# A change to a kernel

A Trainium2 kernel in Tile. Each change is traced through the code before it is run; then its result is given, and at the end why.

## The inputs

From the reference program:

~~~python
D_MODEL = 1024
BATCH = 1
SEQ = 256
DEPTH = 2
GRID_W = 64
CTX_LEN = 256
N_HEADS_A = 4
HEAD_DIM_A = 64
V_DIM_A = 2 * HEAD_DIM_A
ATTN_WIDTH = N_HEADS_A * V_DIM_A
SSM_WIDTH = D_MODEL // 2
SSM_GROUP = 16
SSM_GROUPS = SSM_WIDTH // SSM_GROUP
SSM_STATE = 64
D_FF = 4 * D_MODEL
Q_COLS = N_HEADS_A * 2 * HEAD_DIM_A
K_COLS = N_HEADS_A * 2 * HEAD_DIM_A
V_COLS = ATTN_WIDTH
U_COLS = SSM_WIDTH
G_COLS = 2 * D_MODEL
IN_SPLITS = (Q_COLS, Q_COLS + K_COLS, Q_COLS + K_COLS + V_COLS, Q_COLS + K_COLS + V_COLS + U_COLS)
IN_COLS = Q_COLS + K_COLS + V_COLS + U_COLS + G_COLS
Q_BLOCK = 128
ROPE_BASE = 10000.0
ROPE_AXIS_DIM = HEAD_DIM_A // 2
N_FREQ = ROPE_AXIS_DIM // 2
NORM_EPS = 1e-6
kernel_name = "hybrid_diffattn_s5_dit_trunk"
_drawn_inputs = setup_inputs
def setup_inputs(seed: int = 0) -> dict:
    key = jax.random.key(seed)
    ks = iter(jax.random.split(key, 40))
    def nrm(shape, std):
        return jax.random.normal(next(ks), shape, jnp.float32) * std
    D, G, P, Hg = D_MODEL, SSM_GROUPS, SSM_STATE, SSM_GROUP
    log_lo, log_hi = math.log(1e-3), math.log(1e-1)
    return {
        "x": nrm((BATCH, SEQ, D), 1.0),
        "c": nrm((BATCH, D), 1.0),
        "ctx": nrm((BATCH, CTX_LEN, D), 1.0),
        "c_ctx": nrm((D,), 1.0),
        "ada_w": nrm((DEPTH, D, 6 * D), 0.5 * D ** -0.5),
        "ada_b": nrm((DEPTH, 6 * D), 0.02),
        "norm_g": 1.0 + nrm((DEPTH, 4, D), 0.02),
        "w_in": nrm((DEPTH, D, IN_COLS), D ** -0.5),
        "gate_b": nrm((DEPTH, G_COLS), 0.02),
        "lam_qk": nrm((DEPTH, 4, HEAD_DIM_A), 0.1),
        "subln_g": 1.0 + nrm((DEPTH, V_DIM_A), 0.02),
        "w_br_a": nrm((DEPTH, ATTN_WIDTH, D), ATTN_WIDTH ** -0.5),
        "ssm_a_re": -0.5 * jnp.exp(nrm((DEPTH, 2, G, P), 0.05)),
        "ssm_a_im": jnp.pi * jnp.arange(P, dtype=jnp.float32) + nrm((DEPTH, 2, G, P), 0.01),
        "ssm_b_re": nrm((DEPTH, 2, G, P, Hg), (2 * Hg) ** -0.5),
        "ssm_b_im": nrm((DEPTH, 2, G, P, Hg), (2 * Hg) ** -0.5),
        "ssm_c_re": nrm((DEPTH, 2, G, Hg, P), (2 * P) ** -0.5),
        "ssm_c_im": nrm((DEPTH, 2, G, Hg, P), (2 * P) ** -0.5),
        "ssm_log_dt": log_lo + (log_hi - log_lo) * jax.random.uniform(next(ks), (DEPTH, 2, G), jnp.float32),
        "ssm_d": nrm((DEPTH, SSM_WIDTH), 0.5),
        "w_glu": nrm((DEPTH, SSM_WIDTH, SSM_WIDTH), SSM_WIDTH ** -0.5),
        "b_glu": nrm((DEPTH, SSM_WIDTH), 0.02),
        "w_br_s": nrm((DEPTH, SSM_WIDTH, D), SSM_WIDTH ** -0.5),
        "w_out": nrm((DEPTH, D, D), D ** -0.5),
        "w_mlp1": nrm((DEPTH, D, D_FF), D ** -0.5),
        "b_mlp1": nrm((DEPTH, D_FF), 0.02),
        "w_mlp2": nrm((DEPTH, D_FF, D), D_FF ** -0.5),
        "b_mlp2": nrm((DEPTH, D), 0.02),
    }
def setup_inputs(seed=0):
    import zlib
    import numpy as np
    out = dict(_drawn_inputs(seed))
    spreads = {}
    factors = {'norm_g': 3.332,
     'gate_b': 8.0,
     'lam_qk': 3.576,
     'subln_g': 6.556,
     'ssm_a_re': 200.0,
     'ssm_a_im': 23.504,
     'ssm_b_re': 131.056,
     'ssm_b_im': 123.104,
     'ssm_c_re': 131.616,
     'ssm_c_im': 126.752,
     'ssm_log_dt': 81.392,
     'w_glu': 3.566,
     'b_glu': 45.636,
     'b_mlp1': 6.52,
     'b_mlp2': 29.528}
    for name, (base, spread) in spreads.items():
        noise = np.random.default_rng([zlib.crc32(name.encode()), seed]).standard_normal(out[name].shape)
        drawn = base * np.exp(spread * noise) if base else spread * noise
        out[name] = jnp.asarray(drawn.astype(out[name].dtype))
    for name, factor in factors.items():
        out[name] = (out[name] * factor).astype(out[name].dtype)
    return out
~~~

## The kernel

This version passes the check below. Parts that the changes do not touch are left out, as marked.

~~~python
import math
from contextlib import ExitStack
import numpy as np
import concourse.bass as bass
import concourse.tile as tile
from concourse import mybir
F32 = mybir.dt.float32
F32R = mybir.dt.float32r
BF = mybir.dt.bfloat16
I32 = mybir.dt.int32
AF = mybir.ActivationFunctionType
OP = mybir.AluOpType
AX = mybir.AxisListType
D = 1024
DEPTH = 2
GRID_W = 64
NTOK = 256
NH = 4
NG = 32
HG = 16
NSTATE = 64
T = 8
NCH = NTOK // T
EPS = 1e-6
NUNIT = 114
U_U, U_K, U_V, U_Q, U_GA, U_GLU, U_GS, U_OUT, U_MLP = 0, 4, 8, 12, 16, 28, 30, 42, 50
V_GATE, V_B1, V_BGLU, V_D, V_SUB, NVEC = 0, 16, 48, 52, 56, 57
MAGIC = 12582912.0
def trunk(tc, I, out):
    nc = tc.nc
    ctx = ExitStack()
    with ctx:
        P = lambda name, bufs, **k: ctx.enter_context(tc.tile_pool(name=name, bufs=bufs, **k))
        const = P("const", 1)
        act = P("act", 15)
        rawp = P("raw", 3)
        wp = P("w", 4)
        xp = P("xp", 3)
        mid = P("mid", 6)
        rowp = P("row", 3)
        small = P("small", 6)
        scn = P("scn", 2)
        perl = P("perl", 2)
        chk = P("chk", 1)
        dram = P("dram", 1, space=bass.MemoryType.DRAM)
        pa_ = P("pa", 4, space=bass.MemoryType.PSUM)
        pb_ = P("pb", 2, space=bass.MemoryType.PSUM)
        pc_ = P("pc", 2, space=bass.MemoryType.PSUM)
        V, A, G, PE, S = nc.vector, nc.scalar, nc.gpsimd, nc.tensor, nc.sync
        def shaped(t, shape):
            n = 1
            for s in shape:
                n *= s
            v = t[:, :n]
            if len(shape) == 1:
                return v
            names = "abcde"[:len(shape)]
            return v.rearrange("p (" + " ".join(names) + ") -> p " + " ".join(names),
                               **{c: s for c, s in zip(names, shape)})
        def slot(shape, dt=F32, name="a"):
            return shaped(act.tile([128, 2048], dt, name=name, tag="a"), shape)
        def m2(n=512, dt=F32, name="m"):
            return mid.tile([128, 512], dt, name=name, tag="m")[:, :n]
        def xtile(name="x"):
            return xp.tile([128, 1024], F32, name=name, tag="x")
        def bank(name="mm"):
            return pa_.tile([128, 512], F32, name=name, tag="mm")
        def bbank(name="bb"):
            return pb_.tile([128, 512], F32, name=name, tag="bb")
        def tbank(name="tr"):
            return pc_.tile([128, 512], F32, name=name, tag="tr")
        def f(ap):
            return ap.bitcast(F32)
        def split(hi, lo, src):
            A.activation(hi, src, AF.Copy)
            V.tensor_tensor(lo, src, f(hi), op=OP.subtract)
        def mm3(ps, sh, sl, mh, ml, first, last):
            PE.matmul(ps, sh, mh, start=first, stop=False)
            PE.matmul(ps, sh, ml, start=False, stop=False)
            PE.matmul(ps, sl, mh, start=False, stop=last)
        order = []
        for L in range(DEPTH):
            order += [(L, i) for i in range(U_U, U_V)] + [(L, i) for i in range(U_Q, U_GA)]
            order += [(L, i) for i in range(U_V, U_Q)]
# ... lines 85 to 94 left out
                if g < 7:
                    seq += [U_MLP + 8 * g + 8 + 2 + i for i in range(2)]
            order[mo:] = [(L, i) for i in seq]
        ready = {}
        pos = [0]
        def prefetch(n):
            while pos[0] < len(order) and len(ready) < n:
                L, i = order[pos[0]]
                pos[0] += 1
                raw = rawp.tile([128, 1024], F32, name="raw", tag="raw")
                S.dma_start(out=raw, in_=I["wts"][L, i])
                hi = wp.tile([128, 1024], F32R, name="whi", tag="whi")
                lo = wp.tile([128, 1024], F32R, name="wlo", tag="wlo")
                split(hi, lo, raw)
                ready[L, i] = (hi, lo)
        def unit(L, i, ahead=2):
            prefetch(1)
            assert (L, i) in ready, ((L, i), list(ready))
            u = ready.pop((L, i))
            prefetch(ahead)
            return u
        def uview(u, a):
            return [t.rearrange("p (a c) -> p a c", a=a) for t in u]
        cc = const.tile([128, 8, 2], F32, name="cc")
        S.dma_start(out=cc, in_=I["cc"])
        ident = const.tile([128, 128], F32, name="ident")
        rope = const.tile([128, 2, 256], F32, name="rope")
        vecs = [perl.tile([128, NVEC], F32, name="vec") for L in range(DEPTH)]
        junk = const.tile([128, 512], BF, name="junk")
        def sumsq(src, ss):
            A.activation(junk[:, :src.shape[-1]], src, AF.Square, accum_out=ss)
        def rsq(v, n):
            R = small.tile([128, 6, 4], F32, name="rsq")
# ... lines 128 to 131 left out
            for i in range(3):
                if n == 1:
                    V.tensor_scalar(t, h, y, y, op0=OP.mult, op1=OP.mult)
                else:
                    V.tensor_tensor(t, y, y, op=OP.mult)
                    V.tensor_tensor(t, t, h, op=OP.mult)
# ... lines 138 to 141 left out
        def rms2(srcs):
            ss = small.tile([128, 4], F32, name="ss", tag="ss")
            sumsq(srcs[0], ss[:, 0:1])
            V.tensor_scalar(ss[:, 2:3], ss[:, 0:1], 1.0 / D, EPS, op0=OP.mult, op1=OP.add)
            sumsq(srcs[1], ss[:, 1:2])
            V.scalar_tensor_tensor(ss[:, 3:4], ss[:, 1:2], 1.0 / D, ss[:, 2:3], op0=OP.mult, op1=OP.add)
            return rsq(ss[:, 3:4], 1)
        cs = const.tile([128, 8, 32], F32, name="cs")
        V.memset(cs, 0.0)
        th = small.tile([128, 8, 2], F32, name="thc")
        A.activation(th, cc, AF.Tanh, scale=0.5)
        V.tensor_scalar(th, th, 0.5, 0.5, op0=OP.mult, op1=OP.add)
        V.tensor_tensor(cs[:, :, 0:2], cc, th, op=OP.mult)
        mods, rows = {}, {}
        def ada_gen(L, g):
            ps = bank("ada")
            for k in range(8):
                for jp in range(2):
                    raw = rawp.tile([128, 1024], F32, name="raw", tag="raw")
                    S.dma_start(out=raw, in_=I["ada_w"][L, k * 128:(k + 1) * 128,
                                                       g * 2048 + jp * 1024:g * 2048 + (jp + 1) * 1024])
                    for jj in range(2):
                        j = 2 * jp + jj
                        PE.matmul(ps[32 * j:32 * j + 32, :], cs[:, k, :], raw[:, jj * 512:(jj + 1) * 512],
                                  start=(k == 0), stop=(k == 7))
                yield
            ab = m2(name="ab")
            gr = m2(name="gr")
            S.dma_start(out=ab, in_=I["adab"][L, :, g])
            S.dma_start(out=gr, in_=I["grow"][L, :, g])
            R = rowp.tile([128, 512], F32, name="row", tag="row")
            V.tensor_tensor(R, ps, ab, op=OP.add)
            lo, hi = slice(0, 64), slice(64, 128)
            if g == 0:
                V.scalar_tensor_tensor(R[hi], R[hi], 1.0, gr[hi], op0=OP.add, op1=OP.mult)
            elif g == 1:
                V.tensor_tensor(R[lo], R[lo], gr[lo], op=OP.mult)
            else:
                V.scalar_tensor_tensor(R[lo], R[lo], 1.0, gr[lo], op0=OP.add, op1=OP.mult)
                V.tensor_tensor(R[hi], R[hi], gr[hi], op=OP.mult)
            pt = tbank("modt")
            for cb in range(4):
                PE.transpose(pt[:, cb * 128:(cb + 1) * 128], R[:, cb * 128:(cb + 1) * 128], ident)
            mt = perl.tile([128, 4, 4, 2], F32, name=f"mod{g}")
            V.tensor_copy(mt, pt.rearrange("p (cb j w) -> p j cb w", cb=4, j=4)[:, :, :, 0:2])
            mods[L, g] = mt.rearrange("p j cb v -> p (j cb) v")
            rows[L, g] = R
            yield
        def gate_rep(L, which, vs):
            R, j0 = (rows[L, 1], 0) if which == 0 else (rows[L, 2], 2)
            gg = slot([2, 1024], name="gg")
            for v in vs:
                for j in range(2):
                    ps = tbank("ggp")
                    r = 32 * (j0 + j) + v
                    PE.matmul(ps, ident[:, r:r + 1].to_broadcast([128, 128]), R, start=True, stop=True)
                    A.activation(gg[:, v, j * 512:(j + 1) * 512], ps, AF.Copy)
            return gg
        ssmt = {}
        def vt(n, eng, o, a, b, op):
            eng.tensor_tensor(o, a, b, op=op)
        def ssm_params(L):
            tb = slot([2048], name="sq")
            q = tb[:, 0:960].rearrange("p (n g) -> p n g", g=32)
            S.dma_start(out=q[:, 0:3], in_=I["sa"][L])
            cnt = [3]
            def new():
                cnt[0] += 1
                return q[:, cnt[0] - 1]
            def ts(o, a, s1, s2, o0, o1):
                V.tensor_scalar(o, a, s1, s2, op0=o0, op1=o1)
            def stt(o, a, s, b, o0, o1):
                V.scalar_tensor_tensor(o, a, s, b, op0=o0, op1=o1)
            def tt(o, a, b, op):
                V.tensor_tensor(o, a, b, op=op)
            MU, AD, SU = OP.mult, OP.add, OP.subtract
# ... lines 218 to 220 left out
            def exp_(x, e, em1):
# ... lines 222 to 231 left out
                stt(e, t3, 1.0, s, AD, MU)
                if em1 is not None:
                    tt(t4, t3, s, MU)
                    ts(em1, s, -1.0, None, AD, OP.bypass)
# ... lines 236 to 244 left out
            c1 = 6.28125
            c2 = float(np.round((2 * math.pi - c1) * 2 ** 21) / 2 ** 21)
            c3 = 2 * math.pi - c1 - c2
            ts(t0, phi, 1.0 / (2 * math.pi), MAGIC, MU, AD)
# ... lines 249 to 274 left out
            ts(Lr[:, 1], lm, 1.0, None, AD, OP.bypass)
            den, wr, wi = new(), new(), new()
            tt(t0, re, re, MU)
            tt(t1, im, im, MU)
# ... lines 279 to 282 left out
            tt(t0, t0, t1, AD)
            tt(wr, t0, den, MU)
            tt(t0, Li[:, 1], re, MU)
            tt(t1, lm, im, MU)
            tt(t0, t0, t1, SU)
            tt(wi, t0, den, MU)
            for n in (1, 2, 4):
                w = q[:, 22:22 + n]
                w2 = q[:, 26:26 + n]
                br = Lr[:, n:n + 1].to_broadcast([128, n, 32])
                bi = Li[:, n:n + 1].to_broadcast([128, n, 32])
                xr, xi = Lr[:, 1:1 + n], Li[:, 1:1 + n]
                yr, yi = Lr[:, n + 1:2 * n + 1], Li[:, n + 1:2 * n + 1]
                tt(w, xr, br, MU)
                tt(w2, xi, bi, MU)
                tt(yr, w, w2, SU)
                tt(w, xr, bi, MU)
                tt(w2, xi, br, MU)
                tt(yi, w, w2, AD)
            pcs = slot([640], name="pc")
            pc = pcs[:, 0:512].rearrange("p (r k g) -> p r k g", r=2, k=8)
            pw_ = pcs[:, 512:640].rearrange("p (n g) -> p n g", n=4)
            for r, LL in ((0, Lr), (1, Li)):
                V.tensor_copy(pc[0:64, r], LL[0:64, 0:8])
                V.tensor_copy(pc[64:128, r], LL[64:128, 0:8][:, ::-1])
            ar = perl.tile([128, 2, 2, 32], F32, name="ar")
            V.tensor_copy(ar[:, 0], Lr[:, 8:9].to_broadcast([128, 2, 32]))
            V.tensor_copy(ar[:, 1, 0], Li[:, 8])
            V.tensor_scalar(ar[:, 1, 1], Li[:, 8], -1.0, None, op0=MU)
            for n, src in enumerate((wr, wi, Lr[:, 1], Li[:, 1])):
                V.tensor_copy(pw_[:, n], src)
            ssmt[L] = dict(pc=pc, ar=ar, wr=pw_[:, 0], wi=pw_[:, 1], lr=pw_[:, 2], li=pw_[:, 3])
            ssmt[L]["et"] = [dram.tile([128, 8, 2, 128], F32, name=f"et{L}_{c}") for c in range(4)]
            ssmt[L]["cl"] = [dram.tile([128, 8, 2, 128], F32, name=f"cl{L}_{c}") for c in range(4)]
            ssmt[L]["kd"] = dram.tile([16, 32, 240], F32, name=f"kd{L}")
            yield
        def cmul(o, pr, pi, br, bi, n, engs, sign, shape):
            t = xtile("cm").rearrange("p (g s h) -> p g s h", g=shape[0], s=shape[1])
            e1, e2 = engs
            e1.tensor_tensor(o, pr, br, op=OP.mult)
            e2.tensor_tensor(t, pi, bi, op=OP.mult)
            e1.tensor_tensor(o, o, t, op=sign)
        def ssm_chunk(L, c):
            z = ssmt[L]
            g8 = slice(8 * c, 8 * c + 8)
            bc = chk.tile([128, 2, 8, 16], F32, name="bch")
            cch = chk.tile([128, 2, 8, 16], F32, name="cch")
            S.dma_start(out=bc, in_=I["sb"][L, :, :, g8])
            S.dma_start(out=cch, in_=I["sc"][L, :, :, g8])
            b2 = chk.tile([128, 2, 9, 16], F32, name="b2")
            b3 = chk.tile([128, 2, 8, 16], F32, name="b3")
            V.memset(b2[:, :, 8], 0.0)
            sh = [128, 8, 16]
            def bcast(a):
                return a[:, g8][:, :, None].to_broadcast(sh)
            t = m2(128, name="t").rearrange("p (g h) -> p g h", g=8)
            wr, wi, lr, li = (bcast(z[n]) for n in ("wr", "wi", "lr", "li"))
            br, bi = b2[:, 0, 0:8], b2[:, 1, 0:8]
            V.tensor_tensor(br, bc[:, 0], wr, op=OP.mult)
            V.tensor_tensor(t, bc[:, 1], wi, op=OP.mult)
            V.tensor_tensor(br, br, t, op=OP.subtract)
            V.tensor_tensor(bi, bc[:, 1], wr, op=OP.mult)
            V.tensor_tensor(t, bc[:, 0], wi, op=OP.mult)
            V.scalar_tensor_tensor(bi, bi, -1.0, t, op0=OP.mult, op1=OP.subtract)
            V.tensor_tensor(b3[:, 0], br, lr, op=OP.mult)
            V.tensor_tensor(t, bi, li, op=OP.mult)
            V.tensor_tensor(b3[:, 0], b3[:, 0], t, op=OP.add)
            V.tensor_tensor(b3[:, 1], bi, lr, op=OP.mult)
            V.tensor_tensor(t, br, li, op=OP.mult)
            V.tensor_tensor(b3[:, 1], b3[:, 1], t, op=OP.subtract)
            E = slot([2, 8, 128], name="E")
            pcg = z["pc"][:, :, :, g8]
            full = [128, 8, 8, 16]
            def pw(r, rev):
                a = pcg[:, r]
                if rev:
                    a = a[:, ::-1]
                return a.rearrange("p s g -> p g s")[:, :, :, None].to_broadcast(full)
            def hb(a):
                return a[:, :, None, :].to_broadcast(full)
            Ev = E.rearrange("p r g (s h) -> p r g s h", s=8)
            cmul(Ev[:, 0], pw(0, True), pw(1, True), hb(b3[:, 0]), hb(b3[:, 1]), 0, (V, V), OP.add, (8, 8))
            cmul(Ev[:, 1], pw(0, True), pw(1, True), hb(b3[:, 1]), hb(b3[:, 0]), 0, (G, V), OP.subtract, (8, 8))
            yield
            C = slot([8, 2, 128], name="CL")
            Cv = C.rearrange("p g r (s h) -> p g r s h", s=8)
            cmul(Cv[:, :, 0], pw(0, False), pw(1, False), hb(cch[:, 0]), hb(cch[:, 1]), 0, (V, V), OP.subtract, (8, 8))
            cmul(Cv[:, :, 1], pw(0, False), pw(1, False), hb(cch[:, 1]), hb(cch[:, 0]), 0, (G, V), OP.add, (8, 8))
            S.dma_start(out=z["cl"][c], in_=C)
            yield
            ET = slot([8, 2, 128], name="ET")
            for gp in range(4):
                pt = tbank("ett")
                for gi in range(2):
                    for r in range(2):
                        o = (gi * 2 + r) * 128
                        PE.transpose(pt[:, o:o + 128], E[:, r, 2 * gp + gi, :], ident)
                A.activation(ET[:, 2 * gp:2 * gp + 2].rearrange("p g r s -> p (g r s)"), pt, AF.Copy)
            S.dma_start(out=z["et"][c], in_=ET)
# ... lines 382 to 390 left out
                        PE.matmul(o, b2f[ro, r, gi * 16:gi * 16 + 32], C[ro, gi, r, :],
                                  start=(r == 0), stop=(r == 1), tile_position=(64 * d, 32 * j))
            kt = m2(480, name="kt").rearrange("p (g n) -> p g n", g=2)
            pf, pb_ = (p[:, 0:256].rearrange("p (g n) -> p g n", g=2) for p in pks)
            V.tensor_copy(kt[:, :, 0:128], pb_)
            V.tensor_tensor(kt[:, :, 112:128], kt[:, :, 112:128], pf[:, :, 0:16], op=OP.add)
            V.tensor_copy(kt[:, :, 128:240], pf[:, :, 16:128])
            for j in range(4):
                S.dma_start(out=z["kd"][:, 8 * c + j:8 * c + j + 5:4], in_=kt[32 * j:32 * j + 16])
            yield
        def hstore(nt, name):
            per = 2048 // nt
            tl = [slot([per, nt], F32R, name=name) for _ in range(8 // per)]
            def get(k, n=1):
                t = tl[k // per]
                return t[:, k % per:k % per + n] if n > 1 else t[:, k % per]
            return get
        def norm_r(xt):
            return rms2([xt[:, 0:512], xt[:, 512:1024]])
        def norm_h(xt, r, v, modA, modS, hh, hl, col):
            for q in range(2):
                xn = m2(name="xn")
                V.tensor_scalar(xn, xt[:, q * 512:(q + 1) * 512], r, None, op0=OP.mult)
                pt = tbank("ht")
                for j in range(4):
                    PE.transpose(pt[:, j * 128:(j + 1) * 128], xn[:, j * 128:(j + 1) * 128], ident)
                hf = m2(name="hf")
                for j in range(4):
                    k = 4 * q + j
                    sl = slice(j * 128, (j + 1) * 128)
                    if j % 2:
                        A.activation(hf[:, sl], pt[:, sl], AF.Identity, scale=modA[:, k, v:v + 1],
                                     bias=modS[:, k, v:v + 1])
                    else:
                        V.tensor_scalar(hf[:, sl], pt[:, sl], modA[:, k, v:v + 1], modS[:, k, v:v + 1],
                                        op0=OP.mult, op1=OP.add)
                hf3 = hf.rearrange("p (j t) -> p j t", j=4)
                split(hh(4 * q, 4)[:, :, col:col + 128], hl(4 * q, 4)[:, :, col:col + 128], hf3)
        def resid(src, xt, gg, v, eng):
            r = rms2(src)
            for hf in range(2):
                sl = slice(hf * 512, (hf + 1) * 512)
                t = m2(name="rt")
                eng[hf].tensor_tensor(t, src[hf], gg[:, v, sl], op=OP.mult)
                V.scalar_tensor_tensor(xt[:, sl], t, r, xt[:, sl], op0=OP.mult, op1=OP.add)
        bgq = []
        def pump(n=1):
            for _ in range(n):
                while bgq:
                    try:
                        next(bgq[0])
                        break
                    except StopIteration:
                        bgq.pop(0)
                else:
                    return
        def run(g):
            for _ in g:
                pass
        def step(g, n):
            for _ in range(n):
                if next(g, "end") == "end":
                    return
        ag = ada_gen(0, 0)
        xs = [I["x"][t * 128:(t + 1) * 128] for t in range(4)]
        step(ag, 3)
        S.dma_start(out=ident, in_=I["ident"])
        par = ssm_params(0)
        step(par, 1)
        xt = []
        for t in range(4):
            step(ag, 1)
        S.dma_start(out=rope, in_=I["rope"])
        for L in range(DEPTH):
            S.dma_start(out=vecs[L], in_=I["vec"][L])
        run(par)
        run(ag)
        hh, hl = hstore(512, "hh"), hstore(512, "hl")
        for t in range(4):
            x = xtile()
            S.dma_start(out=x, in_=xs[t])
            r = norm_r(x)
            norm_h(x, r, 1 if t < 2 else 0, mods[0, 0][:, 8:16], mods[0, 0][:, 0:8], hh, hl, t * 128)
        prefetch(2)
        for c in range(3):
            run(ssm_chunk(0, c))
        for L in range(DEPTH):
            last = L == DEPTH - 1
            li = 0.8 - 0.6 * math.exp(-0.3 * L)
            vec = vecs[L]
            z = ssmt[L]
            tiles = [2, 3] if last else [0, 1, 2, 3]
            ntl = len(tiles)
            nt = 256 if last else 512
            t0 = tiles[0]
            lc0 = 256 if last else 0
            if last:
                hh, hl = hh1, hl1
            hv = perl.tile([128, 21], F32, name="hv")
            V.tensor_scalar(hv[:, 0:16], vec[:, V_GATE:V_GATE + 16], 0.5, None, op0=OP.mult)
            V.tensor_scalar(hv[:, 16:20], vec[:, V_BGLU:V_BGLU + 4], 0.5, None, op0=OP.mult)
            V.tensor_scalar(hv[:, 20:21], vec[:, V_SUB:V_SUB + 1], 1.0 - li, None, op0=OP.mult)
            lq = m2(256, name="lamqk")
            S.dma_start(out=lq, in_=I["lamqk"][L:L + 1].to_broadcast([128, 256]))
            lq = lq.rearrange("p (a d) -> p a d", a=4)
            ls = small.tile([128, 4], F32, name="ls", tag="ss")
# ... lines 497 to 499 left out
            A.activation(ls[:, 0:2], ls[:, 0:2], AF.Exp)
            V.tensor_tensor(ls[:, 2:3], ls[:, 1:2], ls[:, 0:1], op=OP.subtract)
            nlam = perl.tile([128, 1], F32, name="nlam")
            V.tensor_scalar(nlam, ls[:, 2:3], -li, None, op0=OP.add)
            def proj(u, mh, ml, c0, n, kn=8, b=0, name="pj", ps=None, bk=bank, o0=0):
                if ps is None:
                    ps = bk(name)
                wh, wl = uview(u, 8)
                for k in range(kn):
                    mm3(ps[:, o0:o0 + n], wh[:, b * kn + k], wl[:, b * kn + k], mh(k)[:, c0:c0 + n],
                        ml(k)[:, c0:c0 + n], k == 0, k == kn - 1)
                return ps
            def halves(units, mh, ml, name):
                us = [unit(L, i, 4 - len(units)) for i in units]
                pss = [bank(name) for _ in units]
                for c0 in (0, 256):
                    for u, ps in zip(us, pss):
                        proj(u, mh, ml, c0, 256, ps=ps, o0=c0)
                return pss
            if L == 0:
                bgq.append(ssm_chunk(0, 3))
                bgq.append(ada_gen(0, 1))
                bgq.append(ada_gen(0, 2))
            uT = slot([4, 512], name="uT")
            ud = dram.tile([512, 512], F32, name=f"ud{L}")
            pss = halves([U_U + b for b in range(4)], hh, hl, "u")
            for b in range(4):
                A.activation(uT[:, b].rearrange("p (s e c) -> p e s c", s=8, e=2),
                             pss[b].rearrange("p (e s c) -> p e s c", e=2, s=8), AF.Copy)
                A.dma_start(out=ud[b * 128:(b + 1) * 128], in_=uT[:, b])
            U = slot([32, 64], name="U")
            udv = ud.rearrange("(g h) (s c) -> s h g c", h=16, s=8)
            for s in range(8):
                (A if s % 2 else S).dma_start(out=U[16 * s:16 * s + 16], in_=udv[s])
            def rope_(dst, ps, n, scale):
                A.activation(dst, ps[:, :n], AF.Copy, scale=scale)
                lt = dst[:, n - 256:n]
                sh = m2(256, name="sh")
                V.stream_shuffle(sh, lt, [(i + 16) % 32 for i in range(32)])
                G.tensor_tensor(sh, sh, rope[:, 1], op=OP.mult)
                V.tensor_tensor(lt, lt, rope[:, 0], op=OP.mult)
                V.tensor_tensor(lt, lt, sh, op=OP.add)
            kT = slot([4, 512], name="kT")
            for b in range(4):
                ps = proj(unit(L, U_K + b), hh, hl, 0, 512, name="k")
                rope_(kT[:, b], ps, 512, 1.0)
                pump(2)
            Vt = [slot([32, 2, 32], name="Vt") for _ in range(2)]
            Ur = U.rearrange("p g (e c) -> p g e c", e=2)[:, :, :, ::-1]
            def vgen():
                for c in range(4):
                    ET = slot([8, 2, 128], name="ETl")
                    S.dma_start(out=ET, in_=z["et"][c])
                    for g4 in range(2):
                        ps = bbank("V")
                        pv = ps.rearrange("p (g r i) -> p g r i", g=4, r=2)
                        for gi in range(4):
                            g = 8 * c + 4 * g4 + gi
                            for r in range(2):
                                e = ET[:, 4 * g4 + gi, r]
                                PE.matmul(pv[0:64, gi, r], e[:, 0:64], U[:, g], start=True, stop=True)
                                PE.matmul(pv[64:128, gi, r], e[:, 64:128], Ur[:, g], start=True, stop=True)
                        gs = slice(8 * c + 4 * g4, 8 * c + 4 * g4 + 4)
                        for e in range(2):
                            A.activation(Vt[e][:, :, :, gs].rearrange("p i r g -> p g r i"),
                                         pv[:, :, :, 32 * e:32 * e + 32], AF.Copy)
                        yield
            vg = vgen()
            qT = slot([4, nt], name="qT")
            for b in range(4):
                ps = proj(unit(L, U_Q + b), hh, hl, lc0, nt, name="q")
                rope_(qT[:, b], ps, nt, 0.125)
                step(vg, 2)
                pump()
            def scan():
                for i in range(1, 63):
                    cur, prev = Vt[i // 32][:, i % 32], Vt[(i - 1) // 32][:, (i - 1) % 32]
                    s1 = scn.tile([128, 2, 32], F32, name="s1")
                    s2 = scn.tile([128, 2, 32], F32, name="s2")
                    V.tensor_tensor(s1, prev, z["ar"][:, 0], op=OP.mult)
                    V.tensor_tensor(s2, prev[:, ::-1], z["ar"][:, 1], op=OP.mult)
                    V.tensor_tensor(cur, cur, s1, op=OP.add)
                    V.tensor_tensor(cur, cur, s2, op=OP.add)
                    yield
            vb = [bank("v") for _ in range(4)]
            Vk = slot([4, 512], name="Vk")
            sc = scan()
            for uu in range(4):
                wh, wl = uview(unit(L, U_V + uu), 2)
                for kk in range(2):
                    k = 2 * uu + kk
                    for t in range(4):
                        c = slice(t * 128, t * 128 + 128)
                        mm3(vb[t], hh(k)[:, c], hl(k)[:, c], wh[:, kk], wl[:, kk], k == 0, k == 7)
                step(sc, 10)
                pump()
            for t in range(4):
                A.activation(Vk[:, t], vb[t], AF.Copy)
            def segtiles():
                if not last:
                    yield 0, 256
                    yield 1, 256
                yield 2, 512
                yield 3, 512
            oh, ol = slot([4, nt], F32R, name="oh"), slot([4, nt], F32R, name="ol")
            def att1(t, nk, h):
                qc = (t - t0) * 128
                mx = small.tile([128, 2], F32, name="mx", tag="mx")
                lsum = small.tile([128, 2], F32, name="lsum", tag="lsum")
# ... lines 609 to 622 left out
            def att2(t, nk, h, p, po):
                pt = tbank("pdt")
                nkt = nk // 128
                for j in range(nkt):
                    PE.transpose(pt[:, j * 128:(j + 1) * 128], p[:, j * 128:(j + 1) * 128], ident)
                pd = m2(nk, name="pdT")
                A.activation(pd, pt[:, :nk], AF.Copy)
                for j in range(nkt):
                    PE.matmul(po[:, h * 128:(h + 1) * 128], pd[:, j * 128:(j + 1) * 128],
                              Vk[:, j, h * 128:(h + 1) * 128], start=(j == 0), stop=(j == nkt - 1))
            def att3(t, po):
                qc = (t - t0) * 128
                ss = small.tile([128, 4], F32, name="sso", tag="ss")
# ... lines 636 to 669 left out
            def m1(k):
                return m1s[k // per][:, k % per]
# ... lines 672 to 681 left out
            A_ = 2 if not last else 4
            ncol = 128 // A_
            S2 = [slot([16, 2, ncol], name="S2") for _ in range(2)]
            for gh in range(2):
# ... lines 686 to 688 left out
                F_, B_ = slice(0, 64), slice(64, 128)
# ... lines 690 to 701 left out
            def ygen():
                Ms, CLs = {}, {}
                for b in range(8 // A_):
                    ps = bbank("y")
                    for a in range(A_):
                        for gi in range(4):
                            g = b * 4 * A_ + 4 * a + gi
                            if g % 16 == 0:
                                M = slot([16, 128], name="M")
# ... lines 711 to 715 left out
                            if g % 8 == 0:
                                CL = slot([8, 2, 128], name="CLl")
# ... lines 718 to 729 left out
            N = nt
# ... lines 731 to 754 left out
            def pa_unit(fp):
                u = unit(L, U_GA + 3 * fp)
                for b in range(2):
                    k = 2 * fp + b
                    pa = proj(u, lambda j: oh[:, j], lambda j: ol[:, j], 0, nt, kn=4, b=b, name="pa")
                    V.scalar_tensor_tensor(m1(k), m1(k), 1.0, pa[:, :nt], op0=OP.add, op1=OP.mult)
# ... lines 761 to 782 left out
            def yview(t, j):
                if last:
                    return t[:, j]
                return t[:, j].rearrange("p (s e c) -> p e s c", s=8, e=2)
# ... lines 787 to 817 left out
            xd = dram.tile([512, 1024], F32, name=f"xm{L}")
# ... lines 819 to 835 left out
                def later(c):
                    yield from ssm_chunk(L + 1, c)
# ... lines 838 to 840 left out
            def acc(ti, half):
                return accs[ti // 2][:, ti % 2, half * 512:(half + 1) * 512]
# ... lines 843 to 845 left out
            def act2(fb, ps):
                if fb % 2 == 0:
                    hid[fb // 2] = slot([2, 2, nt], F32R, name="hid")
                zz = m2(nt, name="zz")
                V.tensor_scalar(zz, ps[:, :nt], vec[:, V_B1 + fb:V_B1 + fb + 1], 0.0, op0=OP.add, op1=OP.max)
                hi, lo = hid[fb // 2][:, fb % 2, 0], hid[fb // 2][:, fb % 2, 1]
                A.activation(hi, zz, AF.Square)
                G.tensor_tensor(zz, zz, zz, op=OP.mult)
                V.tensor_tensor(lo, zz, f(hi), op=OP.subtract)
                pump()
            def mlp1(fb):
                act2(fb, proj(unit(L, U_MLP + 8 * (fb // 4) + fb % 4), h2, l2, 0, nt, name="m1p", bk=bbank))
            NGRP = 8
# ... lines 859 to 864 left out
            for grp in range(NGRP):
# ... lines 866 to 868 left out
                def hk(k, hl_, c):
                    return hid[(4 * grp + k) // 2][:, k % 2, hl_, c]
# ... lines 871 to 888 left out
                else:
# ... lines 890 to 895 left out
                    if not last:
                        hh1, hl1 = hstore(512, "hh"), hstore(512, "hl")
                        xd = dram.tile([512, 1024], F32, name=f"xe{L}")
# ... lines 899 to 917 left out
def _blocks_a(w, cols):
    k = w.shape[0] // 128
    return w[:, cols].reshape(k, 128, -1, 128).transpose(2, 1, 0, 3)
def _blocks_b(w, n):
    k = w.shape[0] // 128
    return w.reshape(k // 2, 2, 128, n, 512).transpose(3, 0, 2, 1, 4)
def layout(x, c, ctx, c_ctx, ada_w, ada_b, norm_g, w_in, gate_b, lam_qk, subln_g, w_br_a,
           ssm_a_re, ssm_a_im, ssm_b_re, ssm_b_im, ssm_c_re, ssm_c_im, ssm_log_dt, ssm_d,
           w_glu, b_glu, w_br_s, w_out, w_mlp1, b_mlp1, w_mlp2, b_mlp2):
    r = {}
    perm = lambda a: a.reshape(NCH, T, D).transpose(1, 0, 2).reshape(NTOK, D)
    r["x"] = np.concatenate([perm(ctx[0]), perm(x[0])], 0)
    r["cc"] = np.stack([c[0], c_ctx], -1).reshape(8, 128, 2).transpose(1, 0, 2)
    r["ada_w"] = ada_w
    ab = ada_b.reshape(DEPTH, 3, 4, 512).transpose(0, 2, 1, 3)
    r["adab"] = np.repeat(ab, 32, axis=1)
    g = norm_g.reshape(DEPTH, 4, 2, 512)
    gr = np.stack([np.concatenate([g[:, 0], g[:, 0]], 1), np.concatenate([g[:, 1], g[:, 1]], 1),
                   np.concatenate([g[:, 2], g[:, 3]], 1)], 2)
    r["grow"] = np.repeat(gr, 32, axis=1)
    un = []
    for L in range(DEPTH):
        A = lambda w, lo, hi: _blocks_a(w, slice(lo, hi)).reshape(-1, 128, 1024)
        def A4(w):
            b = _blocks_a(w, slice(0, w.shape[1]))
            return b.reshape(-1, 2, 128, 512).transpose(0, 2, 1, 3).reshape(-1, 128, 1024)
        wi = w_in[L]
        parts = [A(wi, 1536, 2048), A(wi, 512, 1024), _blocks_b(wi[:, 1024:1536], 1).reshape(-1, 128, 1024),
                 A(wi, 0, 512)]
        ga, gs = A(wi, 2048, 3072), A(wi, 3072, 4096)
        bra, brs = A4(w_br_a[L]), A4(w_br_s[L])
        for fp in range(4):
            parts += [bra[fp:fp + 1], ga[2 * fp:2 * fp + 2]]
        parts.append(A4(w_glu[L]))
        for fp in range(4):
            parts += [brs[fp:fp + 1], gs[2 * fp:2 * fp + 2]]
        parts.append(_blocks_b(w_out[L], 2).reshape(-1, 128, 1024))
        m1 = A(w_mlp1[L], 0, 4096)
        m2 = _blocks_b(w_mlp2[L], 2).reshape(2, 8, 2, 128, 1024)
        for gp in range(8):
            parts += [m1[4 * gp:4 * gp + 4], m2[:, gp].reshape(4, 128, 1024)]
        un.append(np.concatenate(parts, 0))
    r["wts"] = np.stack(un)
    assert r["wts"].shape[1] == NUNIT
    fm = lambda a: a.reshape(DEPTH, -1, 128).transpose(0, 2, 1)
    r["vec"] = np.concatenate([fm(gate_b), fm(b_mlp1), fm(b_glu), fm(ssm_d), fm(subln_g)], 2)
    r["b2"] = b_mlp2
    r["lamqk"] = lam_qk.reshape(DEPTH, 256)
    dp = lambda a: a.transpose(0, 1, 3, 2).reshape(DEPTH, 128, NG)
    ld = np.repeat(ssm_log_dt[:, :, None, :], NSTATE, axis=2).reshape(DEPTH, 128, NG)
    r["sa"] = np.stack([dp(ssm_a_re), dp(ssm_a_im), ld], 2)
    bb = lambda a: a.transpose(0, 1, 3, 2, 4).reshape(DEPTH, 128, NG, HG)
    cb = lambda a: a.transpose(0, 1, 4, 2, 3).reshape(DEPTH, 128, NG, HG)
    r["sb"] = np.stack([bb(ssm_b_re), bb(ssm_b_im)], 2)
    r["sc"] = np.stack([cb(ssm_c_re), cb(ssm_c_im)], 2)
    nf = 16
    inv = (np.float32(10000.0) ** (-np.arange(nf, dtype=np.float32) / np.float32(nf))).astype(np.float32)
    tok = np.arange(NTOK).reshape(NCH, T).T.reshape(-1)
    ang = np.stack([(tok // GRID_W).astype(np.float32)[:, None] * inv,
                    (tok % GRID_W).astype(np.float32)[:, None] * inv], 0)
    cos, sin = np.cos(ang).transpose(0, 2, 1), np.sin(ang).transpose(0, 2, 1)
    co = np.concatenate([cos, cos], 1).reshape(64, NTOK)
    si = np.concatenate([-sin, sin], 1).reshape(64, NTOK)
    r["rope"] = np.stack([np.concatenate([co, co]), np.concatenate([si, si])], 1)
    r["ident"] = np.eye(128, dtype=np.float32)
    return {k: np.ascontiguousarray(v, dtype=np.float32) for k, v in r.items()}
def build(arrays):
    import concourse.bacc as bacc
    nc = bacc.Bacc("TRN2", target_bir_lowering=False, num_devices=1)
    I = {k: nc.dram_tensor("in_" + k, v.shape, mybir.dt.from_np(v.dtype), kind="ExternalInput").ap()
         for k, v in arrays.items()}
    out = nc.dram_tensor("out_0", (NTOK, D), F32, kind="ExternalOutput").ap()
    with tile.TileContext(nc) as tc:
        trunk(tc, I, out)
    return nc
def kernel(**inputs):
    from concourse.bass_utils import run_bass_kernel_spmd
    arrays = layout(**{k: np.asarray(v) for k, v in inputs.items()})
    nc = build(arrays)
    r = run_bass_kernel_spmd(nc, [{"in_" + k: v for k, v in arrays.items()}], core_ids=[0])
    o = r.results[0]["out_0"]
    return np.ascontiguousarray(o.reshape(T, NCH, D).transpose(1, 0, 2).reshape(1, NTOK, D))
~~~

## The check

Each version is built for the chip and then run in the instruction-level simulator with its race detector on. The run must end, and the outputs must be finite and agree with the reference within bounds. A version can fail by a data race, a semaphore race, a deadlock, NaN or inf, wrong values, a read of memory that it has not written, or a refusal by the build. The simulator fills memory that was never written with NaN and refuses most reads of bytes that still belong to an earlier tile. Tile gives a tile its slot at its first write; tiles of one tag take their slots in the order in which the code first writes them, while other ready work may be reordered; a deadlock over slots is found when the kernel is built. The race detector takes semaphore waits and drains, with what follows from them, as order. Queue order serves between TensorE's matmuls and transposes, except in the row-tile case below; on another engine it does not order a compute instruction's write after an earlier compute instruction's read, whatever the distance. It also counts as data races, when nothing orders them, two engines on one PSUM bank and 32-partition quadrant, reads included; two matmuls from different row tiles of one tiling mode into one bank and quadrant; and two Pool instructions in which different Q7 cores both read or both write the same 16 partitions, the cores being counted from each operand's start partition. A wait on an engine's compute instruction covers its earlier compute instructions. Most reads of SBUF or PSUM bytes last written under another tensor's name are refused, padding included.

## Change 1, to the kernel above

~~~diff
--- before.py
+++ after.py
@@ -30,6 +30,7 @@
     nc = tc.nc
     ctx = ExitStack()
     with ctx:
+        ctx.enter_context(tc.manual_schedule())
         P = lambda name, bufs, **k: ctx.enter_context(tc.tile_pool(name=name, bufs=bufs, **k))
         const = P("const", 1)
         act = P("act", 15)
@@ -41,7 +42,7 @@
         small = P("small", 6)
         scn = P("scn", 2)
         perl = P("perl", 2)
-        chk = P("chk", 1)
+        chk = P("chk", 2)
         dram = P("dram", 1, space=bass.MemoryType.DRAM)
         pa_ = P("pa", 4, space=bass.MemoryType.PSUM)
         pb_ = P("pb", 2, space=bass.MemoryType.PSUM)
@@ -156,10 +157,17 @@
         def ada_gen(L, g):
             ps = bank("ada")
             for k in range(8):
+                first = L == 0 and g == 0
+                if first:
+                    full = slot([2048], name="adaw")
+                    S.dma_start(out=full, in_=I["ada_w"][L, k * 128:(k + 1) * 128, 0:2048])
                 for jp in range(2):
-                    raw = rawp.tile([128, 1024], F32, name="raw", tag="raw")
-                    S.dma_start(out=raw, in_=I["ada_w"][L, k * 128:(k + 1) * 128,
-                                                       g * 2048 + jp * 1024:g * 2048 + (jp + 1) * 1024])
+                    if first:
+                        raw = full[:, jp * 1024:(jp + 1) * 1024]
+                    else:
+                        raw = rawp.tile([128, 1024], F32, name="raw", tag="raw")
+                        S.dma_start(out=raw, in_=I["ada_w"][L, k * 128:(k + 1) * 128,
+                                                           g * 2048 + jp * 1024:g * 2048 + (jp + 1) * 1024])
                     for jj in range(2):
                         j = 2 * jp + jj
                         PE.matmul(ps[32 * j:32 * j + 32, :], cs[:, k, :], raw[:, jj * 512:(jj + 1) * 512],
@@ -204,6 +212,8 @@
             tb = slot([2048], name="sq")
             q = tb[:, 0:960].rearrange("p (n g) -> p n g", g=32)
             S.dma_start(out=q[:, 0:3], in_=I["sa"][L])
+            bcs = slot([4, 32, 16], name="bc")
+            S.dma_start(out=bcs, in_=I["sbc"][L])
             cnt = [3]
             def new():
                 cnt[0] += 1
@@ -311,24 +321,21 @@
             V.tensor_scalar(ar[:, 1, 1], Li[:, 8], -1.0, None, op0=MU)
             for n, src in enumerate((wr, wi, Lr[:, 1], Li[:, 1])):
                 V.tensor_copy(pw_[:, n], src)
-            ssmt[L] = dict(pc=pc, ar=ar, wr=pw_[:, 0], wi=pw_[:, 1], lr=pw_[:, 2], li=pw_[:, 3])
+            ssmt[L] = dict(bc=bcs, pc=pc, ar=ar, wr=pw_[:, 0], wi=pw_[:, 1], lr=pw_[:, 2], li=pw_[:, 3])
             ssmt[L]["et"] = [dram.tile([128, 8, 2, 128], F32, name=f"et{L}_{c}") for c in range(4)]
             ssmt[L]["cl"] = [dram.tile([128, 8, 2, 128], F32, name=f"cl{L}_{c}") for c in range(4)]
             ssmt[L]["kd"] = dram.tile([16, 32, 240], F32, name=f"kd{L}")
             yield
         def cmul(o, pr, pi, br, bi, n, engs, sign, shape):
             t = xtile("cm").rearrange("p (g s h) -> p g s h", g=shape[0], s=shape[1])
-            e1, e2 = engs
+            e1, e2, e3 = engs
             e1.tensor_tensor(o, pr, br, op=OP.mult)
             e2.tensor_tensor(t, pi, bi, op=OP.mult)
-            e1.tensor_tensor(o, o, t, op=sign)
+            e3.tensor_tensor(o, o, t, op=sign)
         def ssm_chunk(L, c):
             z = ssmt[L]
             g8 = slice(8 * c, 8 * c + 8)
-            bc = chk.tile([128, 2, 8, 16], F32, name="bch")
-            cch = chk.tile([128, 2, 8, 16], F32, name="cch")
-            S.dma_start(out=bc, in_=I["sb"][L, :, :, g8])
-            S.dma_start(out=cch, in_=I["sc"][L, :, :, g8])
+            bc, cch = z["bc"][:, 0:2, g8], z["bc"][:, 2:4, g8]
             b2 = chk.tile([128, 2, 9, 16], F32, name="b2")
             b3 = chk.tile([128, 2, 8, 16], F32, name="b3")
             V.memset(b2[:, :, 8], 0.0)
@@ -361,13 +368,13 @@
             def hb(a):
                 return a[:, :, None, :].to_broadcast(full)
             Ev = E.rearrange("p r g (s h) -> p r g s h", s=8)
-            cmul(Ev[:, 0], pw(0, True), pw(1, True), hb(b3[:, 0]), hb(b3[:, 1]), 0, (V, V), OP.add, (8, 8))
-            cmul(Ev[:, 1], pw(0, True), pw(1, True), hb(b3[:, 1]), hb(b3[:, 0]), 0, (G, V), OP.subtract, (8, 8))
+            cmul(Ev[:, 0], pw(0, True), pw(1, True), hb(b3[:, 0]), hb(b3[:, 1]), 0, (V, G, V), OP.add, (8, 8))
+            cmul(Ev[:, 1], pw(0, True), pw(1, True), hb(b3[:, 1]), hb(b3[:, 0]), 0, (G, V, G), OP.subtract, (8, 8))
             yield
             C = slot([8, 2, 128], name="CL")
             Cv = C.rearrange("p g r (s h) -> p g r s h", s=8)
-            cmul(Cv[:, :, 0], pw(0, False), pw(1, False), hb(cch[:, 0]), hb(cch[:, 1]), 0, (V, V), OP.subtract, (8, 8))
-            cmul(Cv[:, :, 1], pw(0, False), pw(1, False), hb(cch[:, 1]), hb(cch[:, 0]), 0, (G, V), OP.add, (8, 8))
+            cmul(Cv[:, :, 0], pw(0, False), pw(1, False), hb(cch[:, 0]), hb(cch[:, 1]), 0, (V, G, V), OP.subtract, (8, 8))
+            cmul(Cv[:, :, 1], pw(0, False), pw(1, False), hb(cch[:, 1]), hb(cch[:, 0]), 0, (G, V, G), OP.add, (8, 8))
             S.dma_start(out=z["cl"][c], in_=C)
             yield
             ET = slot([8, 2, 128], name="ET")
@@ -397,6 +404,7 @@
             V.tensor_copy(kt[:, :, 128:240], pf[:, :, 16:128])
             for j in range(4):
                 S.dma_start(out=z["kd"][:, 8 * c + j:8 * c + j + 5:4], in_=kt[32 * j:32 * j + 16])
+            z["done", c] = True
             yield
         def hstore(nt, name):
             per = 2048 // nt
@@ -451,29 +459,29 @@
             for _ in range(n):
                 if next(g, "end") == "end":
                     return
-        ag = ada_gen(0, 0)
         xs = [I["x"][t * 128:(t + 1) * 128] for t in range(4)]
-        step(ag, 3)
-        S.dma_start(out=ident, in_=I["ident"])
         par = ssm_params(0)
         step(par, 1)
-        xt = []
+        ag = ada_gen(0, 0)
+        step(ag, 2)
+        S.dma_start(out=ident, in_=I["ident"])
+        xt, xr = [], []
         for t in range(4):
+            x = slot([1024], name="x0")
+            S.dma_start(out=x, in_=xs[t])
+            xt.append(x)
             step(ag, 1)
-        S.dma_start(out=rope, in_=I["rope"])
-        for L in range(DEPTH):
-            S.dma_start(out=vecs[L], in_=I["vec"][L])
         run(par)
+        for t in range(4):
+            xr.append(norm_r(xt[t]))
         run(ag)
         hh, hl = hstore(512, "hh"), hstore(512, "hl")
         for t in range(4):
-            x = xtile()
-            S.dma_start(out=x, in_=xs[t])
-            r = norm_r(x)
-            norm_h(x, r, 1 if t < 2 else 0, mods[0, 0][:, 8:16], mods[0, 0][:, 0:8], hh, hl, t * 128)
-        prefetch(2)
-        for c in range(3):
-            run(ssm_chunk(0, c))
+            norm_h(xt[t], xr[t], 1 if t < 2 else 0, mods[0, 0][:, 8:16], mods[0, 0][:, 0:8], hh, hl, t * 128)
+            prefetch(1 + t)
+        for L in range(DEPTH):
+            S.dma_start(out=vecs[L], in_=I["vec"][L])
+        S.dma_start(out=rope, in_=I["rope"])
         for L in range(DEPTH):
             last = L == DEPTH - 1
             li = 0.8 - 0.6 * math.exp(-0.3 * L)
@@ -517,7 +525,9 @@
                         proj(u, mh, ml, c0, 256, ps=ps, o0=c0)
                 return pss
             if L == 0:
-                bgq.append(ssm_chunk(0, 3))
+                for c in range(4):
+                    bgq.append(ssm_chunk(0, c))
+                pump(2)
                 bgq.append(ada_gen(0, 1))
                 bgq.append(ada_gen(0, 2))
             uT = slot([4, 512], name="uT")
@@ -548,6 +558,8 @@
             Ur = U.rearrange("p g (e c) -> p g e c", e=2)[:, :, :, ::-1]
             def vgen():
                 for c in range(4):
+                    while ("done", c) not in z:
+                        pump()
                     ET = slot([8, 2, 128], name="ETl")
                     S.dma_start(out=ET, in_=z["et"][c])
                     for g4 in range(2):
@@ -968,8 +980,7 @@
     r["sa"] = np.stack([dp(ssm_a_re), dp(ssm_a_im), ld], 2)
     bb = lambda a: a.transpose(0, 1, 3, 2, 4).reshape(DEPTH, 128, NG, HG)
     cb = lambda a: a.transpose(0, 1, 4, 2, 3).reshape(DEPTH, 128, NG, HG)
-    r["sb"] = np.stack([bb(ssm_b_re), bb(ssm_b_im)], 2)
-    r["sc"] = np.stack([cb(ssm_c_re), cb(ssm_c_im)], 2)
+    r["sbc"] = np.stack([bb(ssm_b_re), bb(ssm_b_im), cb(ssm_c_re), cb(ssm_c_im)], 2)
     nf = 16
     inv = (np.float32(10000.0) ** (-np.arange(nf, dtype=np.float32) / np.float32(nf))).astype(np.float32)
     tok = np.arange(NTOK).reshape(NCH, T).T.reshape(-1)
~~~

### Trace

1. The hunks, in order.
- `trunk`: enters `tc.manual_schedule()` before any pool or instruction.
- `chk`: bufs 1 to 2.
- `ada_gen`: for (L, g) = (0, 0), one [128, 2048] `act` slot `adaw` per k replaces two `raw` tiles.
- `ssm_params`: new `act` slot `bc`, [4, 32, 16], loaded from `I["sbc"]` and kept in `ssmt[L]["bc"]`.
- `cmul`: three engines, and some multiplies move to GpSimd. `ssm_chunk`: `bc` and `cch` become views, and `z["done", c]` is set at the end.
- Prologue: params first, x in four `act` slots, norms early, `prefetch(1 + t)`, vector and rope loads later, and no chunks run.
- L == 0: four chunks are queued and `pump(2)` runs before the two `ada_gen` are queued.
- `vgen`: pumps until `("done", c)` is in z.
- `layout`: `sb` and `sc` merge into `sbc`.

2. `sbc` layout. Stacking four [DEPTH, 128, 32, 16] arrays on axis 2 gives [2, 128, 4, 32, 16]. `I["sbc"][L]` is therefore [128, 4, 32, 16], which matches the slot. `bc = z["bc"][:, 0:2, g8]` holds b_re and b_im; `2:4` holds c_re and c_im. The later `bc[:, 0]` and `cch[:, 1]` are [128, 8, 16], as before. The DMA writes all 2048 elements before any read, so the values hold.

3. `adaw`. `full` is columns 0:2048 of the k rows. For jp = 1, `raw` is columns 1024:2048, the same as g * 2048 + 1024 at g = 0. The matmuls at k = 0, jp = 1, j = 2 and 3 read 512-column pieces of that half. All are written by the one DMA.

4. GpSimd operands. In `cmul(Ev[:, 0], ..., (V, G, V), ...)`, GpSimd writes `t`, an `xp` tile, from `pc` and `b3`. Everything is in SBUF, so the rule that GpSimd cannot touch PSUM is kept. For (G, V, G), GpSimd writes `o`, VectorE writes `t`, and GpSimd then reads both. All operands start at partition 0, so each core keeps its own 16 partitions. Tile adds the semaphore between `t` and the final operation, so no race appears here.

5. SBUF space. `chk` before: bch 1024 + cch 1024 + b2 1152 + b3 1024 = 4224 bytes. After: 2 * (1152 + 1024) = 4352 bytes, growth 128. The large pools take act 122880, raw 12288, whi and wlo 32768, x 12288, mid 12288 and row 6144, in all 198656. Padding to 32 bytes, the visible const is 4672, perl 2 * 1280 = 2560, scn 1024 and small 6 * 256 = 1536. With `chk` that is 212800 against about 208 KiB. It fits only narrowly on the printed tiles. Left-out lines could add small tags, so the full total cannot be formed.

6. Prologue `act` slots. `sq` and `bc` come first, then rotating `adaw` and four x tiles; `pc` follows in `run(par)`. `hh` and `hl` take two tiles each. Live at the norms: bc, pc, 4 x, 4 for hh/hl = 10, and each `adaw` is released after its matmuls. That is below 15.

7. `act` slots in the q loop. hh/hl 4, bc, pc, uT, kT, U, Vt 2 and qT make 12. With E, C and ET it is 15, and `ETl` is not held beside `ET`. A previous `ETl` is consumed before the next is written. The count reaches the limit without passing it. MLP of layer 0: h2/l2 4, accs about 2, hid up to 4, bc, pc, E, C and ET also come to about 15, but several of those lines are left out.

8. Can the `while` in `vgen` spin forever? For L = 0, chunks 0 to 3 stand at the head of `bgq`, so each `pump()` advances one until the key is set. For L = 1 the chunks come from `later`, which is partly left out. If they are queued or already done, the loop ends.

9. Weight slots. `prefetch(1 + t)` reaches four ready units at t = 3, filling 4 `whi` and 4 `wlo`. `halves` with four units calls `unit(..., 0)`: it pops four and prefetches none, and `prefetch(1)` finds `ready` non-empty at each call. The next write of `whi` comes at the first k unit, after all u matmuls in code order. No cycle arises there.

10. What `manual_schedule` alters. The passing kernel lets ready work overtake work that waits for a slot. A manual schedule takes the code's order as the issue order. Then no tile's slot may be released only through instructions that stand, on the same engine, behind the write that needs it. Tag `mm` has 4 banks and is shared by `ada_gen`, `proj`, `halves` and `vb`. Is any `mm` tile open across four others?

11. The pumps by hand, L = 0. `pump(2)` gives 2, and the k loop's `pump(2)` over four b gives 8, so 10. Each chunk has three visible yields, perhaps one more in the left-out lines. With three, 12 pumps finish the chunks: q b = 0 and b = 1 give pumps 11 and 12, then b = 2 pops chunk 3 and starts `ada_gen(0, 1)`, and b = 3 makes its second step. With four, `vgen` at b = 3 forces chunk 3 to its last yield, and the pump after it pops chunk 3 and starts `ada_gen(0, 1)`. Either way `ps = bank("ada")` has been written by its k = 0 matmuls before `vb`.

12. `ada_gen` reads `ps` in `V.tensor_tensor(R, ps, ab, op=OP.add)` only after eight yields, so at its ninth step. After the q loop it has made one or two steps. Next comes `vb = [bank("v") for _ in range(4)]`. At uu = 0, k = 0, matmuls write vb[0], vb[1] and vb[2] into the three free banks. vb[3] needs a fourth, which `ada` holds.

13. Is `ada` released before that write? Its remaining matmuls and its read come from `pump()` calls at the end of the uu trips, after the write of vb[3] in the same TensorE stream. vb[0] is released by `A.activation(Vk[:, t], vb[t], AF.Copy)` after the whole loop. In code order the vb[3] matmul waits for an `ada` release that stands behind it. That is a cycle over slots.

14. Would the old order escape it? With reordering, the remaining vb[0] matmuls may pass the waiting vb[3] write, after which `A.activation(Vk[:, t], vb[t], AF.Copy)` frees the bank of vb[0]. The new first line takes that escape away. Even with `ada_gen(0, 1)` finished, `ada_gen(0, 2)` opened inside the uu loop would need a fifth bank while all four vb are open.

15. Weighing. Layouts, engines and `act` counts close; the space sum is tight, but growth is only 128 bytes. The fault met first is the `mm` bank cycle between `ada` and vb[3], found while building and the same on every run if the manual schedule keeps code order. The remaining doubt is how strictly it does so. The forecast is a deadlock.

Verdict before the run: it deadlocks (chance of passing: 29 in 100).

### Result

The version deadlocked.

~~~text
DeadlockException: Deadlock detected!
Tile v_1629 (needed by I-1646, InstMatmult from kernel.py::79) is waiting for a slot of tag 'mm' of pool 'pa' (bufs=4); all of that tag's slots are held by ada_1617, v_1626, v_1627, v_1628.
Tile raw_1823 (needed by I-1824, InstDMACopy from kernel.py::169) is waiting for a slot of tag 'raw' (without tag= or offset=, a tile's tag is its name) of pool 'raw' (bufs=3); all of that tag's slots are held by raw_1721, raw_1725, raw_1819.
If the tiles on a line above must be live at the same time, raise bufs= for their tag or give some of them another tag.
  line 1007, in kernel: nc = build(arrays)
  line 1001, in build: with tile.TileContext(nc) as tc:
~~~

## Trying a fix

Steps 12 and 13 found this fault. I-1646 is the write of the fourth `v` bank; `ada_1617` and `v_1626` to `v_1628` hold the four `mm` slots. The `raw_1823` line likely follows from `ada` matmuls queued behind I-1646. Tag `tr` keeps `ada` off `mm` for every later pump too.

~~~diff
--- before.py
+++ after.py
@@ -156,5 +156,5 @@
         mods, rows = {}, {}
         def ada_gen(L, g):
-            ps = bank("ada")
+            ps = tbank("ada")
             for k in range(8):
                 first = L == 0 and g == 0
~~~

The four `v` tiles now have all of `mm`, and pumps between their writes open nothing there. Printed users of `tr` hold one bank at a time, and `ada` is read before `modt` is written, so two banks serve. Chunks and `ada_gen` stand in one queue and do not interleave. A left-out place that holds two `tr` tiles while `ada` is open would deadlock, and the added `bc` slot may exhaust the 15 `act` slots in the MLP. Chance of passing: 57 in 100.

The patched version deadlocked.

~~~text
DeadlockException: Deadlock detected!
Tile raw_2340 (needed by I-2341, InstDMACopy from kernel.py::169) is waiting for a slot of tag 'raw' (without tag= or offset=, a tile's tag is its name) of pool 'raw' (bufs=3); all of that tag's slots are held by raw_2174, raw_2178, raw_2182.
Tile pdt_2119 (needed by I-2120, InstMatmult from kernel.py::639) is waiting for a slot of tag 'tr' of pool 'pc' (bufs=2); all of that tag's slots are held by ada_1617, o_2095.
If the tiles on a line above must be live at the same time, raise bufs= for their tag or give some of them another tag.
  line 1007, in kernel: nc = build(arrays)
  line 1001, in build: with tile.TileContext(nc) as tc:
~~~

### A second try, on top of the first

The first fault is gone: no `v` tile waits any more. The patch fell short, because it moved the open `ada_1617` onto tag `tr`, and its forecast named that danger. In the second message `ada_1617` and `o_2095` hold both `tr` slots and `pdt_2119` needs a third. `att2` writes `po` from `pd`, which is copied out of `pdt`, so `o_2095`, likely that `po`, cannot close before `pdt_2119` is written. `ada_1617` is open since the q loop: after one or two steps there and four pumps in the uu loop, it has made at most six of the nine steps that reach its read. The rest come later in code order. The `raw_2340` line likely follows from matmuls queued behind I-2120. A repair must close every `ada_gen` before attention, where `tr` has no spare bank. Draining `bgq` before `vb` does so in both layers.

~~~diff
--- before.py
+++ after.py
@@ -594,4 +594,6 @@
                     V.tensor_tensor(cur, cur, s2, op=OP.add)
                     yield
+            while bgq:
+                pump()
             vb = [bank("v") for _ in range(4)]
             Vk = slot([4, 512], name="Vk")
~~~

With `bgq` empty before `vb`, no `ada` tile stands open in attention, so `o` and `pdt` have both `tr` banks. The queued `ada_gen(0, 1)` and `ada_gen(0, 2)` run one after the other, and `row` with three slots takes their rows. Keeping `ada` on `tr` leaves `mm` whole for work queued later. Left-out users of `tr` or the count of 15 `act` slots in the MLP, where `later` runs chunks beside the new `bc`, may still deadlock. Chance of passing: 60 in 100.

The patched version passed the check.

The pass shows that the two changes together remove the slot cycles; the first alone met the second deadlock above, the second was not tested without the first, and the patched version was not run on a chip. The patch cures the fault and gives up the overlap of layer 0's remaining `ada_gen` steps with the v loop and attention. "A repair must close every `ada_gen` before attention" is too strong: one on a tag with a spare bank could stay open, as on `bb` if left-out lines leave room. Both tries guessed at left-out lines: the first at other users of `tr`, the second at what `o_2095` is.

## Why change 1 failed

The rule comes from the message and the check's slot rule: a fifth tile of a four-slot tag waits for a release, and no cycle arises only if that release can run first. Under `tc.manual_schedule()` the instructions of each engine keep the code's order, and the results fit this. Before the change, twelve pumps likely left the same bank open too, but work that was ready could pass a waiting write.

On a chip. The build stops while the instructions are being ordered, so no program exists and nothing reaches a chip.

The trace in hindsight. The forecast was right. Steps 10 to 13 decided it.

Step 13 is false in "its read come from `pump()` calls at the end of the uu trips": one or two steps plus four pumps make five or six, and the read needs the ninth, so it stands after the loop. The cycle only gets firmer.

Step 11 left three or four yields open, on left-out `ssm_chunk` lines; the ids in the first message fit four. The doubt in step 15 about how strictly the manual schedule keeps code order is answered by the results, which fit a strict order. The SBUF space of step 5 and the 15 `act` slots of step 7, left open there, suffice in the patched version, since it was built.

To carry over. When a change turns on a manual schedule, list for each pool tag the tiles held open together, those held across generator yields included, and find, by counting pumps where a generator holds one, whether the release of a slot needs instructions that stand, on the same engine, behind the write that needs the slot.
